# A change to a kernel

A Trainium2 kernel in raw Bass. Each change is traced through the code before it is run; then its result is given, and at the end why.

## The inputs

From the reference program:

~~~python
D_MODEL = 1024
BATCH = 1
SEQ = 256
DEPTH = 1
LRU_W = 256
LRU_BLOCKS = 4
LRU_BLOCK_W = LRU_W // LRU_BLOCKS
LRU_C = 8.0
CONV_W = 4
MLSTM_HEADS = 4
MLSTM_HEAD_DIM = 64
MLSTM_W = MLSTM_HEADS * MLSTM_HEAD_DIM
MLSTM_CHUNK = 64
SB_HEADS = 4
SB_HEAD_DIM = 64
SB_W = SB_HEADS * SB_HEAD_DIM
SB_BLOCK = 128
FF = ((8 * D_MODEL // 3 + 255) // 256) * 256
EPS = 1e-6
SPLIT_SIZES = (LRU_W, LRU_W, 2 * MLSTM_W, MLSTM_W, MLSTM_W, MLSTM_HEADS, MLSTM_HEADS,
               SB_W, SB_W, SB_W, D_MODEL, D_MODEL, D_MODEL)
IN_COLS = sum(SPLIT_SIZES)
MIX_WIDTH = D_MODEL
HEAD_DIM = 64
A_WIDTH = D_MODEL // 4
B_WIDTH = D_MODEL // 2
C_WIDTH = D_MODEL // 4
A_HEADS = A_WIDTH // HEAD_DIM
B_HEADS = B_WIDTH // HEAD_DIM
C_GROUPS = C_WIDTH // HEAD_DIM
IN_COLS_2 = 2 * A_WIDTH + 3 * B_WIDTH + 2 * C_WIDTH
CHUNK = 128
MOBA_BLOCK = 256
MOBA_TOPK = 3
Q_BLK = 64
CONV_WIDTH = 31
MEM_LEN = 256
X_HEADS = 4
X_HEAD_DIM = D_MODEL // X_HEADS
D_FF = 4 * D_MODEL
def setup_inputs(seed=0):
    out = dict(first_inputs(seed))
    for name, value in second_inputs(seed + 1).items():
        if name != "x":
            out[name + "_2"] = value
    return out
def setup_inputs(seed=0):
    import zlib
    import numpy as np
    out = dict(_drawn_inputs(seed))
    spreads = {}
    factors = {'norm_mix_g': 3.277,
     'lru_ba': 8.0,
     'lru_bx': 8.0,
     'mlstm_ig_b': 8.0,
     'norm_ffn_g': 3.388,
     'gate_ln_g_2': 3.015,
     'gate_ln_b_2': 7.552,
     'b_s_2': 5.675,
     'b_dw_2': 2.877,
     'conv_gn_b_2': 5.012}
    for name, (base, spread) in spreads.items():
        noise = np.random.default_rng([zlib.crc32(name.encode()), seed]).standard_normal(out[name].shape)
        drawn = base * np.exp(spread * noise) if base else spread * noise
        out[name] = __import__('jax').numpy.asarray(drawn.astype(out[name].dtype))
    for name, factor in factors.items():
        out[name] = (out[name] * factor).astype(out[name].dtype)
    return out
~~~

## The kernel

This version passes the check below. Parts that the changes do not touch are left out, as marked.

~~~python
from contextlib import ExitStack
import math
import concourse.bass as bass
from concourse import mybir
P = 128
T = 256
TT = T // P
D = 1024
KD = D // P
F1 = 2816
F2 = 4096
NB = 512
EPS = 1e-6
RAW = 3
SPLIT = 3
ARENA = 17466
LEAD = 2
# ... lines 18 to 24 left out
VEC_A = [("norm_mix_g", 8), ("norm_ffn_g", 8), ("pre_mix_g_2", 8), ("mem_g_2", 8), ("pre_x_g_2", 8),
         ("pre_ffn_g_2", 8), ("lru_ba", 2), ("lru_bx", 2), ("lru_lambda", 2), ("conv_lru_w", 8),
         ("conv_mlstm_w", 16), ("b_dw_2", 2), ("conv_gn_g_2", 2), ("conv_gn_b_2", 2), ("b_s_2", 4)]
VEC_OFF = {}
_n = 0
for _name, _rows in VEC_A:
    VEC_OFF[_name] = _n
    _n += _rows
VEC_ROWS = _n
DW_TAPS = 31
DW_ROWS = 2 * DW_TAPS
# ... lines 36 to 83 left out
class Semaphores:
    def __init__(self, new):
        self.act_h = new("act_h")
        self.act_hl = new("act_hl")
        self.act_step = new("act_step")
        self.bias_in = new("bias_in")
# ... lines 90 to 93 left out
        self.dist = new("dist")
# ... lines 95 to 100 stand in the diff
        self.gn_sd = new("gn_sd")
        self.gn_sq = new("gn_sq")
# ... lines 103 to 110 left out
        self.ident = new("ident")
# ... lines 112 to 125 left out
        self.lru_in = new("lru_in")
# ... lines 127 to 141 left out
        self.m_yb = new("m_yb")
# ... lines 143 to 148 stand in the diff
        self.mo_o = new("mo_o")
# ... lines 150 to 154 left out
        self.pool_step = new("pool_step")
# ... lines 156 to 174 left out
        self.vec_in = new("vec_in")
        self.vec_out = new("vec_out")
        self.vec_turned = new("vec_turned")
# ... lines 178 to 180 left out
        self.w_used = new("w_used")
# ... lines 182 to 199 left out
        self.y_a = new("y_a")
        self.y_b = new("y_b")
        self.y_c = new("y_c")
# ... lines 203 to 207 left out
def two_blocks(nc, w, out):
    groups, chunks = plan_weights(w)
    n_groups = len(groups)
    ctx = ExitStack()
# ... lines 212 to 217 stand in the diff
        act_h = sb("act_h", [P, KD, T], F32R)
        act_l = sb("act_l", [P, KD, T], F32R)
        hid_h = [sb(f"hid_h{i}", [P, 4, T], F32R) for i in range(2)]
        hid_l = [sb(f"hid_l{i}", [P, 4, T], F32R) for i in range(2)]
        hid1_h = [sb(f"hid1_h{i}", [P, 2, T], F32R) for i in range(2)]
        hid1_l = [sb(f"hid1_l{i}", [P, 2, T], F32R) for i in range(2)]
        x = sb("x", [P, TT, D])
        xn = sb("xn", [P, TT, D])
        diag = sb("diag", [P, TT, P])
        row_g = sb("row_g", [P, D])
        vec_rows = sb("vec_rows", [P, P])
        dw_rows = sb("dw_rows", [P, P])
        vec = sb("vec", [P, VEC_ROWS])
        dw = sb("dw", [P, DW_ROWS])
        ident = sb("ident", [P, P])
        block_mean = sb("block_mean", [P, P])
        if_bias = sb("if_bias", [4, 2])
        neg_half = sb("neg_half", [P, 4])
# ... lines 236 to 241 left out
        arena = sb("arena", [P, ARENA])
        top = [0]
        def carve(*shape):
# ... lines 245 to 251 left out
                a = a.rearrange("p (a b c) -> p a b c", a=shape[0], b=shape[1])
# ... lines 253 to 258 stand in the diff
        s_k = carve(2, T)
        s_v = carve(TT, T)
# ... lines 261 to 271 left out
        era = top[0]
# ... lines 273 to 277 left out
        top1 = top[0]
        top[0] = era
        sb_a = carve(4, DIAG)
        top[0] = max(top[0], top1)
# ... lines 282 to 287 stand in the diff
        h_val = carve(2 * T)
        top[0] = 0
# ... lines 290 to 308 left out
        top[0] = attn
        post_junk = carve(TT, D)
        top[0] = attn
# ... lines 312 to 314 left out
        bank = [ctx.enter_context(nc.psum_tensor(f"bank{i}", [P, NB], F32)) for i in range(8)]
        sem = Semaphores(lambda name: ctx.enter_context(nc.semaphore(name)))
# ... lines 317 to 319 left out
        def low_sem(g):
            return sem.low_by_pool if g % 2 else sem.low_by_dve
        def before(g):
            return g // 2 + 1
        def part(tiles, g):
            _, view, nk, width = groups[g]
            return tiles[g % len(tiles)][:, :].rearrange("p (k n) -> p k n", n=view)[:, 0:nk, 0:width]
        def split_of(kt, is_mem):
# ... lines 328 to 341 stand in the diff
        X_READY_END = 4 + 4 + 2 + 3 * TT
# ... lines 343 to 345 left out
        class Count:
            def __init__(self):
                self.steps, self.counts, self.used, self.pairs = 0, {}, 0, 0
            def seen(self, name, n=1):
                self.counts[name] = self.counts.get(name, 0) + n
                return self.counts[name]
            def step(self):
                self.steps += 1
                return self.steps
# ... lines 355 to 357 left out
            def groups_of(self, key, mode):
                for g, kts in chunks[key]:
                    yield g, kts
                    self.used += 1
# ... lines 362 to 368 stand in the diff
                for src, row, n, d, c, cw in dmas:
                    sp.dma_start(tile[:, 0:n, d:d + cw],
                                 src[row:row + n * P, c:c + cw].rearrange("(k p) n -> p k n", p=P))\
                      .then_inc(raw_in[g % RAW], 16)
            for t in range(TT):
                sp.wait_ge(sem.x_ready, X_READY_END - TT + 1 + t)
                sp.dma_start(out[t * P:(t + 1) * P, :], x[:, t, :]).then_inc(sem.stored, 16)
            sp.wait_ge(sem.stored, 16 * TT)
        @block.gpsimd
        def _(pool):
            me = Count()
            split = [0]
            def split_low(upto):
                while split[0] < min(upto, n_groups):
                    g = split[0]
                    split[0] += 1
                    if g % 2 == 0:
                        continue
                    pool.wait_ge(sem.w_high, g + 1)
                    if g >= SPLIT:
                        pool.wait_ge(sem.w_used, g - SPLIT + 1)
                    pool.tensor_tensor(part(low, g), part(raw, g), f32(part(high, g)), ALU.subtract)\
                        .then_inc(sem.low_by_pool, 1)
            def rsqrt(k, t, halves):
                v = var[:, 2 * k + t:2 * k + t + 1]
                if halves:
                    pool.tensor_scalar(v, sums[:, t, 0:1], sums[:, t, 1:2], EPS, ALU.add, ALU.add)\
                        .then_inc(sem.pool_step, 1)
                else:
                    pool.tensor_scalar(v, sums[:, t, 0:1], EPS, None, ALU.add).then_inc(sem.pool_step, 1)
                pool.wait_ge(sem.pool_step, me.step())
                pool.tensor_tensor(rstd[:, 2 * k + t:2 * k + t + 1], v, neg_half[:, 0:1], ALU.pow)\
                    .then_inc(sem.rstd, 1)
            def setup():
                pool.memset(ident[:, :], 0.0).then_inc(sem.pool_step, 1)
# ... lines 404 to 418 stand in the diff
                                   pattern=[[-1, P]], channel_multiplier=1).then_inc(sem.consts, 1)
                pool.memset(neg_one, -1.0).then_inc(sem.consts, 1)
                pool.memset(head_row[0:4], 0.0).then_inc(sem.pool_step, 1)
                pool.wait_ge(sem.pool_step, me.step())
                pool.affine_select(out=head_row[0:4], in_=head_row[0:4], compare_op=ALU.not_equal, fill=1.0, base=0,
                                   pattern=[[-1, 4], [0, P]], channel_multiplier=1).then_inc(sem.consts, 1)
                pool.memset(block_mean[:, :], 0.0).then_inc(sem.pool_step, 1)
                pool.wait_ge(sem.pool_step, me.step())
# ... lines 427 to 430 left out
            def norm(n):
                for t in range(TT):
                    pool.wait_ge(sem.sumsq, me.seen("sumsq", {FINAL: 2, 1: 3 - 2 * t}.get(n, 1)))
                    rsqrt(n, t, n in (FINAL, 1))
# ... lines 435 to 446 left out
            def block2_masks():
# ... lines 448 to 455 left out
                pool.wait_ge(sem.pool_step, me.step())
# ... lines 457 to 460 left out
            def ln_rstd():
                pool.wait_ge(sem.ln_stat, me.seen("ln_stat", 2))
                v = tiny[:, 17:20:2]
# ... lines 464 to 469 stand in the diff
                    rsqrt(POST + i, t, True)
            def ahead_of(key, mode):
                for g, _ in me.groups_of(key, mode):
# ... lines 473 to 478 stand in the diff
            ahead_of("vo", "T")
            ahead_of("sqk", "C")
            mlstm_cols()
            ahead_of(("gate", 0), "T")
# ... lines 483 to 487 left out
            norm(3)
            ahead_of(("gate", 4), "T")
# ... lines 490 to 495 stand in the diff
            n1 = F1 // 256
# ... lines 497 to 534 left out
        def _(act):
            me = Count()
            split = [0]
            def f(dst, src, func, **k):
                return act.activation(dst, src, func, **k)
            def split_high(upto):
                while split[0] < min(upto, n_groups):
                    g = split[0]
                    split[0] += 1
                    act.wait_ge(raw_in[g % RAW], arrived(g))
                    if g >= SPLIT:
                        act.wait_ge(sem.w_used, g - SPLIT + 1)
                    f(part(high, g), part(raw, g), ACT.Copy).then_inc(sem.w_high, 1)
# ... lines 548 to 567 stand in the diff
                f(tiny[:, 0:2], lam, ACT.Abs).then_inc(sem.act_step, 1)
                act.wait_ge(sem.act_step, me.step())
                f(tiny[:, 2:4], tiny[:, 0:2], ACT.Exp, scale=-1.0).then_inc(sem.lam_e, 1)
            def square(src, t, c, junk, done):
                f(junk, src, ACT.Square, scale=1 / math.sqrt(D), accum_out=sums[:, t, c:c + 1]).then_inc(done, 1)
            def norm_stat(n):
                if n in (1, FINAL):
                    me.seen("tile0_used")
                if n == 1:
                    for c in range(2):
                        for t in range(TT):
                            act.wait_ge(sem.x_ready, me.seen("x_ready"))
                            cut = slice(c * NB, (c + 1) * NB)
                            square(x[:, t, cut], t, c, xn[:, t, cut], sem.sumsq)
                elif n == FINAL:
                    for t in range(TT):
                        for c in range(2):
                            act.wait_ge(sem.x_ready, me.seen("x_ready"))
                            cut = slice(c * NB, (c + 1) * NB)
# ... lines 587 to 605 left out
            def norm_split(n):
                if n != 3:
                    act.wait_ge(sem.w_used, me.used)
                for q in range(4):
                    act.wait_ge(sem.turned, me.seen("turned"))
                    for k in range(2):
                        kt = 2 * q + k
                        ins = f(split_of(kt, n == 3)[0], bank[4 + q][:, k * T:(k + 1) * T], ACT.Copy,
                                scale=col(NORM_GAIN[n], kt))
                    ins.then_inc(sem.act_h, 1)
            def norm(n):
                norm_stat(n)
                norm_split(n)
# ... lines 619 to 669 left out
            def lru_scan():
                act.wait_ge(sem.lru_gelu, me.seen("lru_gelu"))
                f(xa, xa, ACT.Tanh, scale=SQRT_2_PI).then_inc(sem.lru_tg, 1)
# ... lines 673 to 689 left out
            def sb_scores():
# ... lines 691 to 696 left out
                f(flat(sb_a), flat(sb_a), ACT.Exp, scale=-1.0).then_inc(sem.act_step, 1)
                act.wait_ge(sem.act_step, me.step())
                f(flat(sb_a), flat(sb_a), ACT.Ln, bias=1.0).then_inc(sem.sb_ln, 1)
# ... lines 700 to 702 left out
                    f(sb_a[:, h, :], bank[4 + h][:, 0:DIAG], ACT.Exp).then_inc(sem.sb_a, 1)
# ... lines 704 to 715 stand in the diff
                    act.wait_ge(sem.turned, me.seen("turned"))
                    f(flat(act_h[:, 2 * q:2 * q + 2, :]), bank[4 + q][:, :], ACT.Copy, scale=0.5)\
                        .then_inc(sem.act_h, 1)
            def hidden1(c):
                act.wait_ge(sem.w_used, me.used)
                b0, _ = me.pair()
                f(h_act, b0[:, :], ACT.Tanh, scale=0.5).then_inc(sem.hid_t, 1)
                act.wait_ge(sem.hid_a, me.seen("hid_a", 1))
                f(flat(hidden_of(c, True)[0]), h_val, ACT.Copy).then_inc(sem.hid_h, 1)
            def hidden2(c):
                act.wait_ge(sem.w_used, me.used)
                for b in range(2):
                    src = me.pair()[b]
# ... lines 729 to 759 left out
            def moba_turned():
# ... lines 761 to 769 stand in the diff
                act.wait_ge(sem.gn_y, me.seen("gn_y"))
                f(flat(act_h[:, 6:8, :]), cx, ACT.Copy, scale=0.5).then_inc(sem.act_h, 1)
            def post_in(c):
                for t, b in enumerate(me.pair()):
                    if c == 1 and t == 0:
                        act.wait_ge(sem.tile0_used, me.seen("tile0_used"))
                    else:
                        act.wait_ge(sem.w_used, me.used)
# ... lines 778 to 797 left out
            def x_out():
                act.wait_ge(sem.w_used, me.used)
                for q in range(4):
                    act.wait_ge(sem.x_o, me.seen("x_o"))
                    f(flat(act_h[:, 2 * q:2 * q + 2, :]), bank[4 + q][:, :], ACT.Copy).then_inc(sem.act_h, 1)
            def ahead_of(key, mode):
                for g, _ in me.groups_of(key, mode):
                    split_high(g + LEAD + 1)
            def ahead_of_half(key, i):
                split_high(chunks[key][i][0] + LEAD + 1)
# ... lines 808 to 817 stand in the diff
            ifsv_in()
# ... lines 819 to 826 left out
            ahead_of(("gate", 0), "T")
# ... lines 828 to 849 stand in the diff
            for c in range(2):
                ahead_of(("wo", c), "T")
            norm(1)
# ... lines 853 to 885 left out
            ahead_of_half(("kv", 3), 0)
# ... lines 887 to 897 stand in the diff
                post_in(c)
            norm(4)
# ... lines 900 to 917 left out
        def _(dve):
            me = Count()
            split = [0]
            stt, ts, tt = dve.scalar_tensor_tensor, dve.tensor_scalar, dve.tensor_tensor
            MUL, ADD, SUB, MAX, MIN = ALU.mult, ALU.add, ALU.subtract, ALU.max, ALU.min
            def split_low(upto):
                while split[0] < min(upto, n_groups):
                    g = split[0]
                    split[0] += 1
                    if g % 2:
                        continue
                    dve.wait_ge(sem.w_high, g + 1)
                    if g >= SPLIT:
                        dve.wait_ge(sem.w_used, g - SPLIT + 1)
                    tt(part(low, g), part(raw, g), f32(part(high, g)), SUB).then_inc(sem.low_by_dve, 1)
            def setup():
                dve.memset(lru_x[:, :, 0:3], 0.0)
                dve.memset(m_x[:, :, 0:3], 0.0)
# ... lines 936 to 942 stand in the diff
                ts(s_, e, 2.0, None, ADD).then_inc(sem.dve_step, 1)
# ... lines 944 to 946 left out
                tt(s_, s_, e, MUL).then_inc(sem.dve_step, 1)
                dve.wait_ge(sem.dve_step, me.step())
                tt(p_, s_, s_, MUL).then_inc(sem.dve_step, 1)
# ... lines 950 to 965 left out
            def norm_diag(n):
                for t in range(TT):
                    dve.wait_ge(sem.rstd, me.seen("rstd"))
                    ts(diag[:, t, :], ident[:, :], rstd[:, 2 * n + t:2 * n + t + 1], None, MUL).then_inc(sem.diag, 1)
            def norm_split(n):
                for q in range(4):
                    dve.wait_ge(sem.act_h, me.seen("act_h"))
                    for k in range(2):
                        kt = 2 * q + k
                        h_, l_ = split_of(kt, n == 3)
                        ins = stt(l_, bank[4 + q][:, k * T:(k + 1) * T], col(NORM_GAIN[n], kt), f32(h_), MUL, SUB)
                    ins.then_inc(sem.act_hl, 1)
            def norm(n):
                norm_diag(n)
                norm_split(n)
# ... lines 981 to 986 left out
            def conv(dst, src, taps, weight, tiles, first, done=None, tile_of=lambda dst, c: dst[:, c, :]):
                for j in taps:
                    for c in range(tiles):
# ... lines 990 to 994 left out
                        if c == tiles - 1 or (done and j == taps[-1]):
                            if done and j == taps[-1]:
                                ins.then_inc(done, 1)
                            else:
                                ins.then_inc(sem.dve_step, 1)
                                dve.wait_ge(sem.dve_step, me.step())
            def lru_conv():
                dve.wait_ge(sem.lru_in, me.seen("lru_in", 2))
                conv(xa, lru_x, range(4), lambda j, c: col("conv_lru_w", 2 * j + c), 2, 0, sem.lru_conv)
            def if_rows():
                dve.wait_ge(sem.if_turned, me.seen("if_turned"))
                dve.wait_ge(sem.bias_in, me.seen("bias_in", 32))
                ts(rows[0:4, 0, :], bank[6][0:4, T:2 * T], if_bias[:, 1:2], None, ADD)
                ts(rows[0:4, 1, :], bank[6][0:4, 0:T], if_bias[:, 0:1], None, ADD).then_inc(sem.if_rows, 1)
                dve.wait_ge(sem.log_f, me.seen("log_f"))
                r = [rows[0:4, i, :] for i in range(6)]
                stt(r[0], r[0], 0.0, r[2], MIN, SUB).then_inc(sem.dve_step, 1)
# ... lines 1012 to 1052 left out
            def lru_scan():
# ... lines 1054 to 1071 left out
                tt(xa, xa, lru_g, MUL).then_inc(sem.lru_gelu, 1)
                dve.wait_ge(sem.lru_tg, me.seen("lru_tg"))
                stt(lru_g, xa, 1.0, lru_g, ADD, MUL).then_inc(sem.dve_step, 1)
                dve.wait_ge(sem.dve_step, me.step())
                stt(y[:, 0:2, :], lru_g, 0.5, l_s, MUL, MUL).then_inc(sem.y_a, 1)
            def sb_scores():
# ... lines 1078 to 1100 stand in the diff
                    f32(flat(act_h[:, 2 * q:2 * q + 2, :])), MUL, SUB).then_inc(sem.act_hl, 1)
# ... lines 1102 to 1196 left out
            def conv_dw(first, end):
                conv(cv, glu, range(first, end), lambda j, c: dw[:, 2 * j + c:2 * j + c + 1], 2, 0)
            def conv_bias():
                for c in range(2):
                    ts(cv[:, c, :], cv[:, c, :], 0.5, col("b_dw_2", c), MUL, ADD).then_inc(sem.conv_done, 1)
                dve.wait_ge(sem.conv_done, me.seen("conv_done", 2))
            def group_mean():
                dve.wait_ge(sem.gn_mean, me.seen("gn_mean"))
                tt(cx, flat(cv), bank[6][:, :], SUB).then_inc(sem.dve_step, 1)
                dve.wait_ge(sem.dve_step, me.step())
                tt(cs, cx, cx, MUL).then_inc(sem.gn_sq, 1)
            def group_norm():
                dve.wait_ge(sem.gn_sd, me.seen("gn_sd"))
                dve.reciprocal(cs, cs).then_inc(sem.dve_step, 1)
                dve.wait_ge(sem.dve_step, me.step())
                tt(cx, cx, cs, MUL).then_inc(sem.dve_step, 1)
                dve.wait_ge(sem.dve_step, me.step())
                for c in range(2):
                    a = cx[:, c * T:(c + 1) * T]
                    ts(a, a, col("conv_gn_g_2", c), col("conv_gn_b_2", c), MUL, ADD).then_inc(sem.gn_z, 1)
                dve.wait_ge(sem.gn_t, me.seen("gn_t"))
                stt(cx, cs, 1.0, cx, ADD, MUL).then_inc(sem.gn_y, 1)
            def group_norm_low():
                dve.wait_ge(sem.act_h, me.seen("act_h"))
                stt(flat(act_l[:, 6:8, :]), cx, 0.5, f32(flat(act_h[:, 6:8, :])), MUL, SUB).then_inc(sem.act_hl, 1)
            def gain(b, t, c):
# ... lines 1223 to 1225 left out
                cut = slice(c * NB, (c + 1) * NB)
# ... lines 1227 to 1256 left out
            def ahead_of(key, mode):
# ... lines 1258 to 1267 stand in the diff
            ahead_of("vo", "T")
# ... lines 1269 to 1271 left out
            ahead_of(("gate", 0), "T")
# ... lines 1273 to 1286 stand in the diff
            turn_merged()
# ... lines 1288 to 1308 left out
            conv_dw(8, 17)
            ahead_of("za", "T")
            moba_scores(0)
# ... lines 1312 to 1333 stand in the diff
            group_norm_low()
# ... lines 1335 to 1357 left out
        def _(pe):
# ... lines 1359 to 1361 left out
            def mm3(dst, lhs_h, lhs_l, rhs_h, rhs_l, start, stop):
                mm(dst, lhs_l, rhs_h, start, False)
                mm(dst, lhs_h, rhs_l, False, False)
                return mm(dst, lhs_h, rhs_h, False, stop)
            def products(key, mode, c=0, width=NB, fresh=False, tile0=False, first=True, last=True, kt0=0, is_mem=False):
                parity = me.pairs % 2
                ids = chunks[key]
                n_kt = sum(len(kts) for _, kts in ids)
                for g, kts in me.groups_of(key, mode):
                    pe.wait_ge(low_sem(g), before(g))
                    wh, wl = part(high, g), part(low, g)
                    by_tile = tile0 and kts[-1] == n_kt - 1
                    order = [(j, kt, t) for j, kt in enumerate(kts) for t in range(TT)]
                    if by_tile:
                        order = [(j, kt, t) for t in range(TT) for j, kt in enumerate(kts)]
                    for j, kt, t in order:
                        s0, s1 = kt == 0 and first, kt == n_kt - 1 and last
                        tok = slice(t * P, (t + 1) * P)
                        if fresh and t == 0 and kt % 2 == 0:
                            pe.wait_ge(sem.act_hl, me.seen("act_hl"))
# ... lines 1382 to 1388 stand in the diff
                        elif mode == "C":
                            for i in (2 * t, 2 * t + 1):
                                ch = slice(i * P, (i + 1) * P)
# ... lines 1392 to 1401 stand in the diff
                                          wh[:, j, n * NB:(n + 1) * NB], wl[:, j, n * NB:(n + 1) * NB], s0, s1)
# ... lines 1403 to 1420 stand in the diff
                            ins = turn(bank[4 + q][:, k * T + t * P:k * T + (t + 1) * P], xn[:, t, kt * P:(kt + 1) * P])
                    ins.then_inc(sem.turned, 1)
            def norm(src=x):
                for t in range(TT):
                    pe.wait_ge(sem.diag, me.seen("diag"))
                    for kt in range(KD):
                        o = (kt % 2) * T + t * P
                        ins = mm(bank[4 + kt // 2][:, o:o + P], src[:, t, kt * P:(kt + 1) * P], diag[:, t, :])
                        if t == 1 and kt % 2:
                            ins.then_inc(sem.turned, 1)
# ... lines 1431 to 1485 left out
                pe.wait_ge(sem.y_b, me.seen("y_b"))
# ... lines 1487 to 1502 left out
            def sb_out():
                pe.wait_ge(sem.sb_a_masked, me.seen("sb_a_masked", 2))
                pe.wait_ge(sem.sb_a, me.seen("sb_a", 4))
                for h in (0, 1, 2, 3):
# ... lines 1507 to 1513 stand in the diff
                pe.wait_ge(sem.ws_masked, me.seen("ws_masked"))
                for h in range(4):
                    ins = turn(bank[7][:, h * P:(h + 1) * P], spatial_w[:, h, :])
# ... lines 1517 to 1527 left out
            def moba_turn(i):
                if i == 0:
                    pe.wait_ge(sem.mo_sc, me.seen("mo_sc", 4))
# ... lines 1531 to 1536 stand in the diff
                        ins = turn(bank[4 + h][:, k * P:(k + 1) * P], sc[:, 4 * i + h, k * P:(k + 1) * P])
# ... lines 1538 to 1549 left out
            def group_mean():
# ... lines 1551 to 1557 stand in the diff
                for h in range(4):
# ... lines 1559 to 1570 left out
            def x_out():
                pe.wait_ge(sem.x_t, me.seen("x_t", 4))
                for h in range(4):
                    for c in range(2):
                        for m in range(2):
                            ch = slice((2 * h + c) * P, (2 * h + c + 1) * P)
# ... lines 1577 to 1585 stand in the diff
            if_rows()
            pe.wait_ge(sem.qk_in, 2)
            products("vo", "T")
# ... lines 1589 to 1602 left out
            pe.wait_ge(sem.gate_in, 4)
            products(("gate", 3), "T")
            sb_sums()
            pe.wait_ge(sem.gate_in, 6)
# ... lines 1607 to 1622 stand in the diff
                products(("wo", c), "T", fresh=c == 0, tile0=c == 1)
            norm()
# ... lines 1625 to 1649 left out
            products(("kv", 1), "C", is_mem=True)
            pe.wait_ge(sem.v2_in, 2)
# ... lines 1652 to 1669 stand in the diff
                products(("mix_bottom", c), "T", kt0=4, fresh=c == 0, tile0=c == 1, first=False)
            norm()
# ... lines 1672 to 1711 left out
~~~

## The check

Each version is built for the chip and then run in the instruction-level simulator with its race detector on. The run must end, and the outputs must be finite and agree with the reference within bounds. A version can fail by a data race, a semaphore race, a deadlock, NaN or inf, wrong values, a read of memory that it has not written, or a refusal by the build. The simulator fills memory that was never written with NaN and refuses most reads of bytes that still belong to an earlier tile.

## Change 1, to the kernel above

~~~diff
--- before.py
+++ after.py
@@ -95,6 +95,8 @@
         self.dve_step = new("dve_step")
         self.dw_in = new("dw_in")
         self.exp_m = new("exp_m")
+        self.gain_in = new("gain_in")
+        self.gain_turned = new("gain_turned")
         self.gate_in = new("gate_in")
         self.gate_w = new("gate_w")
         self.gn_mean = new("gn_mean")
@@ -143,6 +145,8 @@
         self.mem_in = new("mem_in")
         self.merge = new("merge")
         self.merged = new("merged")
+        self.merged_1 = new("merged_1")
+        self.half_used = new("half_used")
         self.mixed = new("mixed")
         self.mo_max = new("mo_max")
         self.mo_n = new("mo_n")
@@ -212,6 +216,8 @@
     with ctx:
         def sb(name, shape, dt=F32):
             return ctx.enter_context(nc.sbuf_tensor(name, shape, dt))
+        def flat(ap):
+            return ap.rearrange("p a b -> p (a b)")
         raw = [sb(f"raw{s}", [P, GROUP]) for s in range(RAW)]
         high = [sb(f"high{s}", [P, GROUP], F32R) for s in range(SPLIT)]
         low = [sb(f"low{s}", [P, GROUP], F32R) for s in range(SPLIT)]
@@ -253,6 +259,7 @@
             return a
         y = carve(6, T)
         gates = carve(TT, 3 * D)
+        SHARE = top[0]
         m_v = carve(TT, 4, 65)
         m_o = carve(TT, T)
         s_q = carve(2, T)
@@ -282,6 +289,8 @@
         l_r, l_i, l_u, l_a = (gates[:, :, 2 * D + i * T:2 * D + (i + 1) * T] for i in range(4))
         l_s, xa = (gates[:, :, D + NB + i * T:D + NB + (i + 1) * T] for i in range(2))
         mem = arena[:, MEM:MEM + TT * D].rearrange("p (t d) -> p t d", t=TT)
+        share_1 = [arena[:, SHARE + i * NB:SHARE + (i + 1) * NB] for i in range(4)]
+        share_2 = [flat(s_v)] + [arena[:, era + i * NB:era + (i + 1) * NB] for i in range(3)]
         top[0] = 0
         h_act = carve(2 * T)
         h_tmp = carve(2 * T)
@@ -328,14 +337,14 @@
             if is_mem:
                 return hid_h[kt // 4][:, kt % 4, :], hid_l[kt // 4][:, kt % 4, :]
             return act_h[:, kt, :], act_l[:, kt, :]
+        def branch_of(b):
+            return (hid1_h[b], hid1_l[b]) if b < 2 else (act_h[:, 4:6, :], act_l[:, 4:6, :])
         def hidden_of(c, first_ffn):
             return (hid1_h[c % 2], hid1_l[c % 2]) if first_ffn else (hid_h[c % 2], hid_l[c % 2])
         def col(name, i=0):
             return vec[:, VEC_OFF[name] + i:VEC_OFF[name] + i + 1]
         def f32(ap):
             return ap.bitcast(F32)
-        def flat(ap):
-            return ap.rearrange("p a b -> p (a b)")
         def in2(ap):
             return ap.rearrange("p (a b) -> p a b", a=2)
         NORM_GAIN = ["norm_mix_g", "norm_ffn_g", "pre_mix_g_2", "mem_g_2", "pre_x_g_2", "pre_ffn_g_2"]
@@ -362,7 +371,15 @@
                 self.pairs += {"W": 2, "F": 0}.get(mode, 1)
         @block.sync
         def _(sp):
+            sp.dma_start(vec_rows[0:KD, :], w["norm_mix_g"].rearrange("(r c) -> r c", c=P)).then_inc(sem.gain_in, 16)
             for g, (dmas, view, nk, width) in enumerate(groups):
+                if g == RAW:
+                    for name, n in VEC_A[1:]:
+                        sp.dma_start(vec_rows[VEC_OFF[name]:VEC_OFF[name] + n, :], w[name].rearrange("(r c) -> r c", c=P))\
+                          .then_inc(sem.vec_in, 16)
+                    sp.dma_start(dw_rows[0:DW_ROWS, :], w["w_dw_2"].rearrange("(r c) -> r c", c=P)).then_inc(sem.dw_in, 16)
+                    for i, name in enumerate(("mlstm_ig_b", "mlstm_fg_b")):
+                        sp.dma_start(if_bias[:, i:i + 1], w[name].rearrange("(a b) -> a b", b=1)).then_inc(sem.bias_in, 16)
                 if g >= RAW:
                     sp.wait_ge(low_sem(g - RAW), before(g - RAW))
                 tile = part(raw, g)
@@ -404,15 +421,16 @@
                 pool.wait_ge(sem.pool_step, me.step())
                 pool.affine_select(out=ident[:, :], in_=ident[:, :], compare_op=ALU.not_equal, fill=1.0, base=0,
                                    pattern=[[-1, P]], channel_multiplier=1).then_inc(sem.ident, 1)
+                pool.memset(neg_half[:, :], -0.5).then_inc(sem.pool_step, 1)
+                pool.wait_ge(sem.pool_step, me.step())
+            def constants():
                 pool.memset(gate_w[0], 0.0)
-                pool.memset(neg_half[:, :], -0.5)
                 pool.memset(gate_w[1], 0.0).then_inc(sem.pool_step, 1)
                 pool.wait_ge(sem.pool_step, me.step())
                 for i, name in enumerate(("lru_wa", "lru_wx")):
                     for g in range(4):
                         q = 64 * (g % 2)
                         pool.dma_start(gate_w[i][q:q + 64, g // 2, q:q + 64], w[name][g]).then_inc(sem.gate_w, 16)
-                split_low(LEAD)
                 pool.memset(neg_tri, -1.0).then_inc(sem.pool_step, 1)
                 pool.wait_ge(sem.pool_step, me.step())
                 pool.affine_select(out=neg_tri, in_=neg_tri, compare_op=ALU.is_ge, fill=0.0, base=0,
@@ -464,6 +482,12 @@
                 pool.tensor_scalar(v, v, EPS, None, ALU.add).then_inc(sem.pool_step, 1)
                 pool.wait_ge(sem.pool_step, me.step())
                 pool.tensor_tensor(rstd[:, 24:26], v, neg_half[:, 0:2], ALU.pow).then_inc(sem.ln_rstd, 1)
+            def merge_1():
+                for c in range(2):
+                    for t in range(TT):
+                        pool.wait_ge(sem.merge, 4 + 2 * c + t + 1)
+                        m = xn[:, t, c * NB:(c + 1) * NB]
+                        pool.tensor_tensor(m, m, share_1[2 * c + t], ALU.add).then_inc(sem.merged_1, 1)
             def post_norm(i):
                 for t in range(TT):
                     pool.wait_ge(sem.post_sum, me.seen("post_sum", 2 if i == 2 else 3 - 2 * t))
@@ -473,6 +497,8 @@
                     split_low(g + LEAD + 1)
             setup()
             norm(0)
+            split_low(LEAD)
+            constants()
             ahead_of("lru", "C")
             ahead_of("qk", "C")
             ahead_of("ifsv", "T")
@@ -490,6 +516,8 @@
             ahead_of(("gate", 5), "T")
             for b in range(3):
                 ahead_of(("branch", b), "W")
+                if b == 1:
+                    merge_1()
             for c in range(2):
                 ahead_of(("wo", c), "T")
             norm(1)
@@ -548,20 +576,17 @@
             def setup():
                 act.dma_start(x[:, 0, :], w["x"][0:P, :]).then_inc(sem.x_in, 16)
                 act.dma_start(x[:, 1, :], w["x"][P:T, :]).then_inc(sem.x1_in, 16)
-                for name, n in VEC_A:
-                    act.dma_start(vec_rows[VEC_OFF[name]:VEC_OFF[name] + n, :], w[name].rearrange("(r c) -> r c", c=P))\
-                       .then_inc(sem.vec_in, 16)
-                act.dma_start(dw_rows[0:DW_ROWS, :], w["w_dw_2"].rearrange("(r c) -> r c", c=P))\
-                   .then_inc(sem.dw_in, 16)
-                for i, name in enumerate(("mlstm_ig_b", "mlstm_fg_b")):
-                    act.dma_start(if_bias[:, i:i + 1], w[name].rearrange("(a b) -> a b", b=1)).then_inc(sem.bias_in, 16)
                 load_row("final_norm_g")
-                split_high(LEAD)
+                split_high(1)
             def load_row(name):
                 act.dma_start(row_g[:, :], w[name].partition_broadcast(P)).then_inc(sem.row_in, 16)
+            def gain_0():
+                act.wait_ge(sem.gain_turned, 1)
+                f(vec[:, 0:KD], bank[4][:, 0:KD], ACT.Copy).then_inc(sem.vec_out, 1)
+                act.wait_ge(sem.vec_out, me.seen("vec_out"))
             def vectors():
                 act.wait_ge(sem.vec_turned, me.seen("vec_turned", 2))
-                f(vec[:, :], bank[4][:, 0:VEC_ROWS], ACT.Copy).then_inc(sem.vec_out, 1)
+                f(vec[:, KD:VEC_ROWS], bank[4][:, KD:VEC_ROWS], ACT.Copy).then_inc(sem.vec_out, 1)
                 f(dw[:, :], bank[4][:, P:P + DW_ROWS], ACT.Copy).then_inc(sem.vec_out, 1)
                 act.wait_ge(sem.vec_out, me.seen("vec_out", 2))
                 lam = vec[:, VEC_OFF["lru_lambda"]:VEC_OFF["lru_lambda"] + 2]
@@ -704,12 +729,11 @@
             def sb_out():
                 act.wait_ge(sem.sb_o, me.seen("sb_o"))
                 f(flat(y[:, 4:6, :]), bank[4][:, :], ACT.Copy).then_inc(sem.y_c, 1)
-            def split_y():
-                act.wait_ge(sem.y_a, 1)
-                act.wait_ge(sem.y_b, 1)
-                act.wait_ge(sem.y_c, 1)
-                act.wait_ge(sem.w_used, me.used)
-                f(flat(act_h[:, 0:6, :]), flat(y[:, 0:6, :]), ACT.Copy).then_inc(sem.act_h, 1)
+            def high_of_branch(b):
+                act.wait_ge((sem.y_a, sem.y_b, sem.y_c)[b], 1)
+                if b == 2:
+                    act.wait_ge(sem.w_used, me.used)
+                f(flat(branch_of(b)[0]), flat(y[:, 2 * b:2 * b + 2, :]), ACT.Copy).then_inc(sem.act_h, 1)
             def turn_merged():
                 act.wait_ge(sem.w_used, me.used)
                 for q in range(4):
@@ -761,9 +785,10 @@
                 for h in range(4):
                     act.wait_ge(sem.mo_turned, me.seen("mo_turned"))
                     f(pt[:, h, :], bank[4 + h][:, 0:DIAG], ACT.Copy).then_inc(sem.mo_t, 1)
-            def group_norm():
+            def group_sd():
                 act.wait_ge(sem.gn_var, me.seen("gn_var"))
                 f(cs, bank[7][:, :], ACT.Sqrt, bias=EPS).then_inc(sem.gn_sd, 1)
+            def group_tanh():
                 act.wait_ge(sem.gn_z, me.seen("gn_z", 2))
                 f(cs, cx, ACT.Tanh, scale=0.5).then_inc(sem.gn_t, 1)
             def group_norm_high():
@@ -808,10 +833,13 @@
                 me.used += 1
                 me.pairs += i
             setup()
-            vectors()
-            norm(0)
+            gain_0()
+            norm_stat(0)
+            split_high(LEAD)
+            norm_split(0)
             ahead_of("lru", "C")
             copy_pair(lru_x[:, :, 3:], lru_g, sem.lru_in)
+            vectors()
             ahead_of("qk", "C")
             copy_pair(m_x[:, 0:2, 3:], m_x[:, 2:4, 3:], sem.qk_in)
             ahead_of("ifsv", "T")
@@ -828,22 +856,24 @@
             gate_in(0)
             ahead_of(("gate", 1), "T")
             gate_in(1)
-            lru_scan()
             ahead_of(("gate", 2), "T")
             gate_in(2)
             mlstm_turn()
+            lru_scan()
             sb_scores()
             ahead_of(("gate", 3), "T")
             gate_in(3)
             sb_sums()
             norm_stat(3)
+            for b in range(2):
+                high_of_branch(b)
             ahead_of(("gate", 4), "T")
             gate_in(4)
             norm_split(3)
             sb_out()
             ahead_of(("gate", 5), "T")
             gate_in(5)
-            split_y()
+            high_of_branch(2)
             for b in range(3):
                 ahead_of(("branch", b), "W")
             turn_merged()
@@ -887,11 +917,12 @@
             moba_turned()
             ahead_of_half(("kv", 3), 1)
             kv_in(3)
+            group_sd()
             high_of_bank(0, bank[5], sem.ya2_turned)
             high_of_bank(2, bank[4], sem.mo_o)
             for c in range(2):
                 ahead_of(("mix_top", c), "T")
-            group_norm()
+            group_tanh()
             group_norm_high()
             for c in range(2):
                 ahead_of(("mix_bottom", c), "T")
@@ -936,7 +967,6 @@
                 dve.memset(m_v[:, :, :, 64:65], 1.0)
                 dve.memset(ones4[0:4], 1.0).then_inc(sem.dve_step, 1)
                 dve.wait_ge(sem.dve_step, me.step())
-                split_low(LEAD)
             def vectors():
                 dve.wait_ge(sem.lam_e, me.seen("lam_e"))
                 e, s_, p_, q_ = tiny[:, 2:4], tiny[:, 4:6], tiny[:, 6:8], tiny[:, 14:16]
@@ -1078,23 +1108,27 @@
                 dve.wait_ge(sem.sb_ln, me.seen("sb_ln"))
                 for h in range(4):
                     stt(sb_a[:, h, :], bank[4 + h][:, 0:DIAG], 0.0, sb_a[:, h, :], MAX, ADD).then_inc(sem.sb_sp, 1)
-            def split_y():
+            def low_of_branch(b):
                 dve.wait_ge(sem.act_h, me.seen("act_h"))
-                tt(flat(act_l[:, 0:6, :]), flat(y[:, 0:6, :]), f32(flat(act_h[:, 0:6, :])), SUB).then_inc(sem.act_hl, 1)
+                h_, l_ = branch_of(b)
+                tt(flat(l_), flat(y[:, 2 * b:2 * b + 2, :]), f32(flat(h_)), SUB).then_inc(sem.act_hl, 1)
             def merge(b):
-                dve.wait_ge(sem.w_used, me.used)
                 for c in range(2):
+                    if c == 0:
+                        dve.wait_ge(sem.half_used, me.seen("half_used"))
+                    else:
+                        dve.wait_ge(sem.w_used, me.used)
                     for t in range(TT):
                         src = me.pair(1 - c)[t]
                         g = gates[:, t, b * D + c * NB:b * D + (c + 1) * NB]
-                        m = xn[:, t, c * NB:(c + 1) * NB]
-                        if b == 0:
-                            stt(m, g, 1.0, src[:, :], ADD, MUL).then_inc(sem.merge, 1)
-                        else:
-                            tmp = (h_act, h_tmp)[t]
-                            stt(tmp, g, 1.0, src[:, :], ADD, MUL).then_inc(sem.merge, 1)
-                            dve.wait_ge(sem.merge, 4 * b + 2 * c + t + 1)
-                            tt(m, m, tmp, ADD).then_inc(sem.merged, 1)
+                        share = (xn[:, t, c * NB:(c + 1) * NB], share_1[2 * c + t], share_2[2 * c + t])[b]
+                        stt(share, g, 1.0, src[:, :], ADD, MUL).then_inc(sem.merge, 1)
+                    if b == 2:
+                        for t in range(TT):
+                            m = xn[:, t, c * NB:(c + 1) * NB]
+                            dve.wait_ge(sem.merge, 8 + 2 * c + t + 1)
+                            dve.wait_ge(sem.merged_1, 2 * c + t + 1)
+                            tt(m, m, share_2[2 * c + t], ADD).then_inc(sem.merged, 1)
             def low_of_bank(q, scale=1.0, b=None):
                 dve.wait_ge(sem.act_h, me.seen("act_h"))
                 stt(flat(act_l[:, 2 * q:2 * q + 2, :]), (b or bank[4 + q])[:, :], scale,
@@ -1258,10 +1292,12 @@
                 for g, _ in me.groups_of(key, mode):
                     split_low(g + LEAD + 1)
             setup()
-            vectors()
-            norm(0)
+            norm_diag(0)
+            split_low(LEAD)
+            norm_split(0)
             ahead_of("lru", "C")
             lru_conv()
+            vectors()
             ahead_of("qk", "C")
             ahead_of("ifsv", "T")
             if_rows()
@@ -1273,14 +1309,16 @@
             mlstm_scores()
             ahead_of(("gate", 1), "T")
             mlstm_out()
+            ahead_of(("gate", 2), "T")
             lru_scan()
-            ahead_of(("gate", 2), "T")
             sb_scores()
             ahead_of(("gate", 3), "T")
+            for b in range(2):
+                low_of_branch(b)
             ahead_of(("gate", 4), "T")
             norm(3)
             ahead_of(("gate", 5), "T")
-            split_y()
+            low_of_branch(2)
             for b in range(3):
                 ahead_of(("branch", b), "W")
                 merge(b)
@@ -1312,22 +1350,22 @@
             conv_dw(17, 20)
             moba_norm(0)
             ahead_of("v2", "T")
+            conv_dw(20, 24)
             za_in()
             moba_scores(1)
             ln_apply()
+            conv_dw(24, 28)
             ahead_of(("kv", 1), "C")
+            conv_dw(28, DW_TAPS)
+            conv_bias()
             moba_norm(1)
-            conv_dw(20, 25)
             ahead_of(("kv", 2), "T")
             low_of_bank(1, b=bank[4])
+            group_mean()
             spatial()
-            conv_dw(25, 29)
             ahead_of(("kv", 3), "T")
-            conv_dw(29, DW_TAPS)
-            conv_bias()
             low_of_bank(0, b=bank[5])
             low_of_bank(2, b=bank[4])
-            group_mean()
             for c in range(2):
                 ahead_of(("mix_top", c), "T")
             group_norm()
@@ -1382,7 +1420,7 @@
                         if mode == "F":
                             in_h, in_l = (half[:, kt, :] for half in hidden_of(c, key[0] == "down1"))
                         else:
-                            in_h, in_l = split_of(2 * c + kt if mode == "W" else kt0 + kt, is_mem)
+                            in_h, in_l = split_of(kt0 + kt, is_mem)
                         if mode == "T":
                             ins = mm3(bank[2 * parity + t][:, 0:width], in_h[:, tok], in_l[:, tok],
                                       wh[:, j, 0:width], wl[:, j, 0:width], s0, s1)
@@ -1392,10 +1430,6 @@
                                 o = (i % 2) * T
                                 ins = mm3(bank[2 * parity + i // 2][:, o:o + T], wh[:, j, ch], wl[:, j, ch],
                                           in_h, in_l, s0 and o == 0, s1)
-                        elif mode == "W":
-                            for n in range(2):
-                                ins = mm3(bank[2 * ((parity + n) % 2) + t][:, :], in_h[:, tok], in_l[:, tok],
-                                          wh[:, j, n * NB:(n + 1) * NB], wl[:, j, n * NB:(n + 1) * NB], s0, s1)
                         else:
                             for n in range(2):
                                 ins = mm3(bank[4 + 2 * t + n][:, :], in_h[:, tok], in_l[:, tok],
@@ -1403,18 +1437,42 @@
                         if by_tile and t == 0 and s1:
                             ins.then_inc(sem.tile0_used, 1)
                     ins.then_inc(sem.w_used, 1)
+            def branch_products(b):
+                parity = me.pairs % 2
+                for g, kts in me.groups_of(("branch", b), "W"):
+                    pe.wait_ge(low_sem(g), before(g))
+                    wh, wl = part(high, g), part(low, g)
+                    for n in range(2):
+                        if b:
+                            pe.wait_ge(sem.merge, 4 * (b - 1) + 2 * n + 2)
+                        elif n:
+                            pe.wait_ge(sem.gate_in, 12)
+                        cut = slice(n * NB, (n + 1) * NB)
+                        for t in range(TT):
+                            tok = slice(t * P, (t + 1) * P)
+                            for kt in kts:
+                                in_h, in_l = branch_of(b)
+                                ins = mm3(bank[2 * ((parity + n) % 2) + t][:, :], in_h[:, kt, tok], in_l[:, kt, tok],
+                                          wh[:, kt, cut], wl[:, kt, cut], kt == 0, kt == kts[-1])
+                        ins.then_inc((sem.half_used, sem.w_used)[n], 1)
             def turn(dst, src):
                 n = src.shape[0]
                 return pe.transpose(dst, src, ident[0:n, 0:n])
+            def gain_0():
+                pe.wait_ge(sem.ident, me.seen("ident"))
+                pe.wait_ge(sem.gain_in, 16)
+                turn(bank[4][:, 0:KD], vec_rows[0:KD, :]).then_inc(sem.gain_turned, 1)
+                pe.wait_ge(sem.vec_out, me.seen("vec_out"))
             def vectors():
-                pe.wait_ge(sem.ident, me.seen("ident"))
-                pe.wait_ge(sem.vec_in, me.seen("vec_in", 16 * len(VEC_A)))
+                pe.wait_ge(sem.vec_in, 16 * (len(VEC_A) - 1))
                 turn(bank[4][:, 0:VEC_ROWS], vec_rows[0:VEC_ROWS, :]).then_inc(sem.vec_turned, 1)
                 pe.wait_ge(sem.dw_in, me.seen("dw_in", 16))
                 turn(bank[4][:, P:P + DW_ROWS], dw_rows[0:DW_ROWS, :]).then_inc(sem.vec_turned, 1)
                 pe.wait_ge(sem.vec_out, me.seen("vec_out", 2))
             def turn_x():
                 for q in range(4):
+                    if q % 2 == 0:
+                        pe.wait_ge(sem.merged, me.seen("merged", 2))
                     for k in range(2):
                         for t in range(TT):
                             kt = 2 * q + k
@@ -1507,7 +1565,6 @@
                     ins = weighted(bank[4][:, (h // 2) * T:(h // 2 + 1) * T], s_v, sb_a, h, h, h < 2)
                 ins.then_inc(sem.sb_o, 1)
             def turn_merged():
-                pe.wait_ge(sem.merged, me.seen("merged", 8))
                 pe.wait_ge(sem.y_c, 1)
                 turn_x()
             def spatial_w_turn():
@@ -1531,6 +1588,7 @@
                 else:
                     pe.wait_ge(sem.act_hl, me.seen("act_hl"))
                     pe.wait_ge(sem.ya2_tok, me.seen("ya2_tok", 2))
+                    pe.wait_ge(sem.gn_sq, me.seen("gn_sq"))
                 for h in range(4):
                     pe.wait_ge(sem.mo_n, me.seen("mo_n"))
                     for k in range(3):
@@ -1551,7 +1609,6 @@
                 pe.wait_ge(sem.conv_done, me.seen("conv_done", 2))
                 mm(bank[6][:, :], block_mean[:, :], flat(cv)).then_inc(sem.gn_mean, 1)
             def group_var():
-                pe.wait_ge(sem.gn_sq, me.seen("gn_sq"))
                 mm(bank[7][:, :], block_mean[:, :], cs).then_inc(sem.gn_var, 1)
             def x_scores():
                 pe.wait_ge(sem.xq_in, 4)
@@ -1577,9 +1634,10 @@
                             ins = mm(bank[4 + h][:, c * T:(c + 1) * T], v_mem[:, m, ch], x_pt[:, h, m, :],
                                      start=m == 0, stop=m == 1)
                     ins.then_inc(sem.x_o, 1)
-            vectors()
+            gain_0()
             norm()
             products("lru", "C", fresh=True)
+            vectors()
             products("qk", "C")
             pe.wait_ge(sem.lru_in, 2)
             products("ifsv", "T", width=264)
@@ -1607,16 +1665,14 @@
             products(("gate", 4), "T")
             pe.wait_ge(sem.sb_a, 4)
             norm(mem)
-            pe.wait_ge(sem.act_hl, me.seen("act_hl", 4))
+            pe.wait_ge(sem.act_hl, me.seen("act_hl", 3))
             sb_out()
             pe.wait_ge(sem.gate_in, 8)
             products(("gate", 5), "T")
-            pe.wait_ge(sem.act_hl, me.seen("act_hl"))
             for b in range(3):
-                pe.wait_ge(sem.gate_in, 12)
-                if b:
-                    pe.wait_ge(sem.merge, 4 * b)
-                products(("branch", b), "W", b)
+                if b == 2:
+                    pe.wait_ge(sem.act_hl, me.seen("act_hl", 4))
+                branch_products(b)
             turn_merged()
             pe.wait_ge(sem.merge, 12)
             for c in range(2):
@@ -1652,18 +1708,18 @@
             pe.wait_ge(sem.mo_t, me.seen("mo_t", 4))
             moba_values(0)
             spatial()
+            group_mean()
             products(("kv", 2), "T", is_mem=True)
             moba_turn(1)
             pe.wait_ge(sem.kv_in, 4)
             products(("kv", 3), "T", is_mem=True)
             pe.wait_ge(sem.mo_t, me.seen("mo_t", 4))
+            group_var()
             turn_256(bank[5], vn).then_inc(sem.ya2_turned, 1)
             moba_values(1)
-            group_mean()
             pe.wait_ge(sem.act_hl, me.seen("act_hl"))
             pe.wait_ge(sem.kv_in, 6)
             products(("mix_top", 0), "T", last=False)
-            group_var()
             pe.wait_ge(sem.kv_in, 8)
             products(("mix_top", 1), "T", last=False)
             for c in range(2):
~~~

### Trace

1. Hunks in order.
- Semaphores: adds gain_in, gain_turned, merged_1, half_used.
- `flat` moves up. share_1 (4×512 from SHARE) and share_2 (s_v plus 3×512 from era) are new views of the arena.
- `branch_of`: hid1 pair 0 or 1, else act_h/act_l[4:6].
- Sync: vec_rows[0:8] first on gain_in; at g == 3 the other 14 vectors (vec_in), dw_in and bias_in.
- Pool: neg_half earlier, constants() after norm(0), new merge_1.
- Act: those loads leave setup; gain_0 is new; vectors writes vec[:, 8:88] and moves behind `copy_pair(lru_x ...)`; split_y becomes high_of_branch; lru_scan moves; group_norm splits into group_sd and group_tanh.
- DVE: vectors moves behind lru_conv; low_of_branch and a new merge; conv_dw pieces and group_mean move.
- PE: mode "W" becomes branch_products; gain_0; vectors after the lru products; act_hl counts 3 and 4; group_mean, group_var and the gn_sq wait move.

2. Sync loads. VEC_ROWS = 48 + 6 + 8 + 16 + 6 + 4 = 88. VEC_A has 15 entries, so 14 DMAs give 224, and PE waits `16 * (len(VEC_A) - 1)` = 224, the full total. Rows 0:8 come under gain_in, waited for at 16 in PE gain_0. Is anything read from vec_rows early? PE's turn of rows 0:88 follows both waits. This closes.

3. gain_0. PE turns vec_rows[0:8] into bank[4][:, 0:8] and increments gain_turned. Act waits 1, copies to vec[:, 0:8], vec_out = 1. PE waits vec_out 1 before norm() writes bank 4. Act waits vec_out itself before norm_split(0) uses col("norm_mix_g"). DVE norm_split waits act_h, incremented by Act after that copy. This closes.

4. Second use of bank 4. PE vectors() writes bank 4 after `products("lru", "C", fresh=True)`, which waits for four act_hl increments. The last DVE read of bank 4 in norm_split comes before act_hl 1, and Act's read before act_h 1. Lru products write banks 0 to 3. Act then waits vec_turned 2, makes vec_out 2 and 3, and PE waits 1 + 2 = 3. This closes for the bank.

5. Does every reader of vec[:, 8:88] come after Act's new, later copy? Act's order is:
`copy_pair(lru_x[:, :, 3:], lru_g, sem.lru_in)`
`vectors()`
DVE's order is:
`ahead_of("lru", "C")`
`lru_conv()`
`vectors()`
lru_conv is `dve.wait_ge(sem.lru_in, me.seen("lru_in", 2))`, then `conv(xa, lru_x, range(4), lambda j, c: col("conv_lru_w", 2 * j + c), 2, 0, sem.lru_conv)`. conv_lru_w starts at row 48 + 6 = 54, so tap 0 reads vec columns 54 and 55, tap 1 reads 56 and 57, and tap 3 reads 60 and 61. These bytes are written only by `f(vec[:, KD:VEC_ROWS], bank[4][:, KD:VEC_ROWS], ACT.Copy)` in Act vectors().

6. Is there an order from that write to the read? lru_in reaches 2 with copy_pair's copies, ahead of the vec copy in Act's queue, so it says nothing of the later copy. The other order on DVE was the lam_e wait in DVE vectors(), which Act increments after vec_out 3; it now stands behind lru_conv. DVE's ahead_of("lru") waits on w_high increments by split_high calls that Act makes before copy_pair. No printed wait on DVE names vec_out at all. The arithmetic lines inside conv (990 to 994) are left out; the diff leaves them alone, and the printed parts of conv wait only on dve_step. The suspicion does not close.

7. Timing of that pair. When the second lru copy completes, DVE is released and Act proceeds to `act.wait_ge(sem.vec_turned, ...)`. If PE's two turns are done, the vec copy of 80 columns runs alongside the conv's first taps. If they are not done, the conv reads columns nobody has written, which hold NaN, and Act then overwrites columns that DVE has read unordered. Either way the write and the read of vec[:, 54:62] are unordered. The Trainium skill states that the engines run in parallel and synchronise only through semaphores, so no queue order joins Act with DVE. This is a data race.

8. Remaining places: branch inputs. act_hl totals: norm 0 gives 4, branches 0 and 1 give 2, norm 3 gives 4, branch 2 gives 1. PE's `seen("act_hl", 3)` is 7: both branches and the first norm-3 quarter, which frees bank 4 for sb_out. Then 4 more is 11, the total. This closes.

9. branch_products(0), n = 0, has no gate_in wait of its own. It writes the pair of gate 4, whereas PE last waited gate_in 8. Is gate_in(4) finished? act_hl 7 needs Act's first norm_split(3) copy, which Act issues after gate_in(4) on its in-order queue. If gate_in(4) is an Act copy, as its place in Act's list indicates, it is ahead of it; its body is left out. For n = 1 the wait is 12. Later halves wait merge 4(b−1)+2n+2: for b = 1, 2 and 4; for b = 2, 6 and 8. These match DVE's order. This closes as far as printed.

10. merge. b = 0 fills xn with merge 1 to 4; b = 1 fills share_1 with 5 to 8; b = 2 fills share_2 with 9 to 12. merge_1 on Pool waits 5, 6, 7, 8 and adds SBUF operands only, so no PSUM reaches Pool. DVE's last add waits merge 8+2c+t+1 and merged_1 2c+t+1. merged totals 4; turn_x waits 2 at q = 0 and 2 more at q = 2, covering columns 0:512 and 512:1024. This closes.

11. Group norm. PE group_mean fills bank 6; moba_turn(1) overwrites banks 4 to 7 only after gn_sq, which DVE raises after reading bank 6. group_var writes bank 7 after mo_t 4, when Act has read the turned tiles. DVE group_mean comes after conv_bias, which raises conv_done 2, so no cycle shows. The spatial bank is left out and not judged.

12. Weighing. The certain fault is step 6: lru_conv reads the conv_lru_w columns with nothing ordering it after Act's copy. It is met very early, before any output exists. On a schedule where PE is late the same read would also be a read of unwritten memory, but the unordered pair is there on every schedule, and the race detector is on. Forecast: a data race on vec, with a read of unwritten memory as the second possibility. Forecast: a data race on vec, with NaN as the second possibility.

Verdict before the run: it fails with a data race (chance of passing: 4 in 100).

### Result

The version failed with a data race.

~~~text
RaceCondition: Single-core race (core 0)
READ(vec) without proper synchronization with prior op WRITE(vec) which is Activation instruction #21, but this READ is only synchronized with Activation instructions through #20.
Prior Instruction I-715 : ACT Activation wait:S[vec_turned]>=2 out=[dt.float32@vec_set+8:[[88, 128], [1, 80]]] in=[dt.float32@bank4_set+8:[[512, 128], [1, 80]], 0, 1, 0] func=ActivationFunctionType.Copy  update:S[vec_out]++1
Current Instruction I-1553 : DVE TensorScalarPtr wait:S[lru_in]>=2 out=[dt.float32@arena_set+3328:[[17466, 128], [1, 256]]] in=[dt.float32@arena_set+15400:[[17466, 128], [1, 256]], dt.float32@vec_set+54:[[88, 128], [1, 1]]] op0=AluOpType.mult reverse0=False op1=AluOpType.bypass reverse1=False apply_transpose=False is_tensor_scalar_addr=False is_scalar_tensor_tensor=False is_tensor_tensor_scan=False negate_second_output=False 
~~~

## Trying a fix

Step 6 found it: I-715 writes vec[:, 8:88] and raises vec_out, while I-1553 reads vec column 54 after lru_in 2 only. The DVE wait needs vec_out 3. The moved lru_scan likely lost a similar order before Act reuses its operands; y_a supplies that.

~~~diff
--- before.py
+++ after.py
@@ -861,4 +861,5 @@
             mlstm_turn()
             lru_scan()
+            act.wait_ge(sem.y_a, 1)
             sb_scores()
             ahead_of(("gate", 3), "T")
@@ -1031,4 +1032,5 @@
             def lru_conv():
                 dve.wait_ge(sem.lru_in, me.seen("lru_in", 2))
+                dve.wait_ge(sem.vec_out, 3)
                 conv(xa, lru_x, range(4), lambda j, c: col("conv_lru_w", 2 * j + c), 2, 0, sem.lru_conv)
             def if_rows():
~~~

vec_out totals 3, one from gain_0 and two from vectors, so the conv follows the copy. PE reaches its turns without the conv, so no cycle shows. Act waits for y_a only after supplying lru_tg, and DVE needs neither sb_scores nor gate 3 for it. Left-out lines and the many reused arena ranges may still hide a second race. Chance of passing: 77 in 100.

The patched version passed the check.

The run confirms the missing order and the vec_out 3 wait; the patched version was not run on a chip. That wait cures the race, though it also holds the conv for the dw copy, where vec_out 2 would cover the columns. The y_a wait guesses at left-out lines and no run tested it alone. By the printed lines, placing DVE's `vectors()` before `lru_conv()` would order the read too (not run).

## Why change 1 failed

The deciding rule is in the Trainium skill's architecture page: engines run in parallel and meet only through semaphores, so a wait on one Act instruction orders nothing that Act does later.

Before the change `vectors()` stood ahead of `norm(0)` on both engines. DVE's `dve.wait_ge(sem.lam_e, me.seen("lam_e"))` then preceded the conv. A chip would be harmed too, because the conv can read unwritten weights (not run).

The trace in hindsight. The forecast was right, and steps 5 and 6 decided it. Step 4 is false in "Lru products write banks 0 to 3": parity is 0 and `i // 2` is 0 or 1, so they write banks 0 and 1; bank 4 stays clear. Step 11 is false in "after mo_t 4": PE's second `me.seen("mo_t", 4)` waits for 8, and its conclusion stands. Step 6 left conv's omitted lines open; the message settles it, since the reading instruction carries only the lru_in wait. Step 9 leaned on the left-out body of gate_in, and step 11 left the spatial bank unjudged; the patched version keeps both orders and passes. The trace did not weigh what moving `lru_scan` does to the arena ranges it reads. The patched version has an added wait there, so its pass does not say whether one was missing.

To carry over. When a load or copy of constants is moved later on one engine, list every reader of those columns and find, for each, a wait on an increment made by the copy itself or by something ordered after it (for a reader on the same engine as the copy, an explicit drain between the two serves too); a chain of such waits through other engines serves as well. A wait on an earlier instruction of the same writer does not cover it.
